# A change to a kernel

A Trainium2 kernel in Tile. Each change is traced through the code before it is run; then its result is given, and at the end why.

## The inputs

From the reference program:

~~~python
D_MODEL = 1024
BATCH = 1
SEQ = 1024
DEPTH = 1
DEC_BATCH = 1
DEC_SEQ = 32
PAST_LEN = 2048
CHUNK = 64
N_MEM = 256
EPS = 1e-6
A_HEADS = 4
A_HEAD_DIM = 128
A_WIDTH = A_HEADS * A_HEAD_DIM
B_WIDTH = D_MODEL
B_BLOCKS = 16
B_BLOCK_DIM = B_WIDTH // B_BLOCKS
CONV_W = 4
LRU_C = 8.0
C_HEADS = 4
C_HEAD_DIM = 128
C_WIDTH = C_HEADS * C_HEAD_DIM
N_BRANCH = 3
IN_COLS = 4 * A_WIDTH + 2 * B_WIDTH + 2 * C_WIDTH + N_BRANCH * D_MODEL
kernel_name = 'hybrid_hgrn2_rglru_memxattn_stream_step'
_drawn_inputs = setup_inputs
def setup_inputs(seed: int = 0) -> dict:
    key = jax.random.key(seed)
    ks = jax.random.split(key, 32)
    f32 = jnp.float32
    def nrm(k, shape, s):
        return jax.random.normal(k, shape, f32) * s
    u = jax.random.uniform(ks[19], (DEPTH, B_WIDTH), f32, 0.9, 0.999)
    sg = u ** (1.0 / LRU_C)
    return {
        'x_prompt': nrm(ks[0], (BATCH, SEQ, D_MODEL), 1.0),
        'x_sample': nrm(ks[1], (DEC_BATCH, DEC_SEQ, D_MODEL), 1.0),
        'mem_prompt': nrm(ks[2], (BATCH, N_MEM, D_MODEL), 1.0),
        'cache_mem_k': nrm(ks[3], (DEPTH, DEC_BATCH, N_MEM, C_HEADS, C_HEAD_DIM), 1.0),
        'cache_mem_v': nrm(ks[4], (DEPTH, DEC_BATCH, N_MEM, C_HEADS, C_HEAD_DIM), 1.0),
        'state_hgrn': nrm(ks[5], (DEPTH, DEC_BATCH, A_HEADS, A_HEAD_DIM, A_HEAD_DIM), 0.5),
        'state_conv': nrm(ks[6], (DEPTH, DEC_BATCH, CONV_W - 1, B_WIDTH), 1.0),
        'state_lru': nrm(ks[7], (DEPTH, DEC_BATCH, B_WIDTH), 0.5),
        'g_mix': 1.0 + nrm(ks[8], (DEPTH, D_MODEL), 0.05),
        'w_in': nrm(ks[9], (DEPTH, D_MODEL, IN_COLS), D_MODEL ** -0.5),
        'lb_logits': nrm(ks[10], (DEPTH + 1, A_WIDTH), 0.1),
        'g_a_out': 1.0 + nrm(ks[11], (DEPTH, A_WIDTH), 0.05),
        'w_a_down': nrm(ks[12], (DEPTH, A_WIDTH, D_MODEL), A_WIDTH ** -0.5),
        'w_conv': nrm(ks[13], (DEPTH, CONV_W, B_WIDTH), CONV_W ** -0.5),
        'b_conv': nrm(ks[14], (DEPTH, B_WIDTH), 0.01),
        'w_lru_r': nrm(ks[15], (DEPTH, B_BLOCKS, B_BLOCK_DIM, B_BLOCK_DIM), B_BLOCK_DIM ** -0.5),
        'b_lru_r': nrm(ks[16], (DEPTH, B_WIDTH), 0.01),
        'w_lru_i': nrm(ks[17], (DEPTH, B_BLOCKS, B_BLOCK_DIM, B_BLOCK_DIM), B_BLOCK_DIM ** -0.5),
        'b_lru_i': nrm(ks[18], (DEPTH, B_WIDTH), 0.01),
        'lru_lambda': jnp.log(sg) - jnp.log1p(-sg),
        'w_b_down': nrm(ks[20], (DEPTH, B_WIDTH, D_MODEL), B_WIDTH ** -0.5),
        'g_mem': 1.0 + nrm(ks[21], (DEPTH, D_MODEL), 0.05),
        'w_mem_k': nrm(ks[22], (DEPTH, D_MODEL, C_WIDTH), D_MODEL ** -0.5),
        'w_mem_v': nrm(ks[23], (DEPTH, D_MODEL, C_WIDTH), D_MODEL ** -0.5),
        'w_c_down': nrm(ks[24], (DEPTH, C_WIDTH, D_MODEL), C_WIDTH ** -0.5),
        'w_out': nrm(ks[25], (DEPTH, D_MODEL, D_MODEL), D_MODEL ** -0.5),
        'g_final': 1.0 + nrm(ks[26], (D_MODEL,), 0.05),
    }
def setup_inputs(seed=0):
    import zlib
    import numpy as np
    out = dict(_drawn_inputs(seed))
    spreads = {}
    factors = {'g_a_out': 3.702, 'b_lru_r': 21.387, 'b_lru_i': 8.0, 'cache_mem_k': 3.472}
    for name, (base, spread) in spreads.items():
        noise = np.random.default_rng([zlib.crc32(name.encode()), seed]).standard_normal(out[name].shape)
        drawn = base * np.exp(spread * noise) if base else spread * noise
        out[name] = jnp.asarray(drawn.astype(out[name].dtype))
    for name, factor in factors.items():
        out[name] = (out[name] * factor).astype(out[name].dtype)
    return out
~~~

## The kernel

This version passes the check below.

~~~python
from contextlib import ExitStack
import concourse.bass as bass
import concourse.tile as tile
from concourse import mybir
from concourse._compat import with_exitstack
F32 = mybir.dt.float32
F32R = mybir.dt.float32r
U32 = mybir.dt.uint32
AF = mybir.ActivationFunctionType
OP = mybir.AluOpType
AX = mybir.AxisListType
PS = bass.MemoryType.PSUM
D = 1024
NSMP = 32
GN = (384, 384, 288)
EPS = 1e-6
V_BCONV, V_BR, V_BI, V_LAM, V_WC, V_SC, V_SL, V_LB, V_GA = 0, 8, 16, 24, 32, 64, 88, 96, 104
NV = 108
C_QA, C_FA, C_VA, C_GA, C_XB, C_GB, C_QC, C_GC, C_ZA, C_ZB, C_ZC = (
    0, 512, 1024, 1536, 2048, 3072, 4096, 4608, 5120, 6144, 7168)
T_BUFS, T2_BUFS = 45, 24
@with_exitstack
def kernel_body(ctx: ExitStack, tc: tile.TileContext, I, O):
    nc = tc.nc
    const = ctx.enter_context(tc.tile_pool(name="const", bufs=1))
    hpool = ctx.enter_context(tc.tile_pool(name="hT", bufs=1))
    wpool = ctx.enter_context(tc.tile_pool(name="w", bufs=2))
    kvp = ctx.enter_context(tc.tile_pool(name="kv", bufs=6))
    small = ctx.enter_context(tc.tile_pool(name="small", bufs=6))
    dense = ctx.enter_context(tc.tile_pool(name="dense", bufs=3, space=PS))
    aux = ctx.enter_context(tc.tile_pool(name="aux", bufs=5, space=PS))
    ctx.enter_context(tc.manual_schedule())
    def copy_r(out, in_):
        nc.scalar.activation(out, in_, AF.Copy)
    def sub_r(out, a, hi, eng=None):
        (eng or nc.vector).tensor_tensor(out, a, hi.bitcast(F32), op=OP.subtract)
    def split(hi, lo, x, eng=None):
        copy_r(hi, x)
        sub_r(lo, x, hi, eng)
    def mms(ps, pairs):
        n = len(pairs)
        out = []
        for i, (ah, al, bh, bl) in enumerate(pairs):
            out.append((ps, ah, bh, i == 0, False))
            out.append((ps, ah, bl, False, False))
            out.append((ps, al, bh, False, i == n - 1))
        return out
    def issue(ms):
        for ps, a, b, st, sp in ms:
            nc.tensor.matmul(ps, a, b, start=st, stop=sp)
    def mm3(ps, pairs):
        issue(mms(ps, pairs))
    def abank(name):
        return aux.tile([128, 512], F32, tag="a", name=name)
    def dbank(name):
        return dense.tile([128, 512], F32, tag="d", name=name)
    slow, fast = [], []
    def advance(lst):
        for g in list(lst):
            try:
                next(g)
            except StopIteration:
                lst.remove(g)
    def start(gen, quick=False):
        (fast if quick else slow).append(gen)
    def slot(ms, after=None):
        if len(ms) > 12:
            h = len(ms) // 2
            issue(ms[:h])
            advance(fast)
            issue(ms[h:])
        else:
            issue(ms)
        advance(fast)
        advance(slow)
        if after is not None:
            after()
    loaded, prepped = {}, {}
    wtiles = []
    def wload(n):
        if n >= len(wtiles) or n in loaded:
            return
        src, r0, kt, c0 = wtiles[n]
        raw = wpool.tile([128, 8, 128], F32, tag="raw", name="wraw")
        nc.sync.dma_start(raw[:, :kt, :], src[r0:r0 + kt * 128, c0:c0 + 128].rearrange("(k p) c -> p k c", p=128))
        loaded[n] = raw
    def wprep(n, eng=None):
        if n >= len(wtiles) or n in prepped:
            return
        wload(n)
        raw = loaded.pop(n)
        kt = wtiles[n][2]
        hi = wpool.tile([128, 8, 128], F32R, tag="hi", name="whi")
        lo = wpool.tile([128, 8, 128], F32R, tag="lo", name="wlo")
        split(hi[:, :kt, :], lo[:, :kt, :], raw[:, :kt, :], eng)
        loaded[n] = None
        prepped[n] = (hi, lo)
        wload(n + 1)
        wload(n + 2)
    wcur = [0]
    def wtile(slots, eng=None):
        n = wcur[0]
        wcur[0] += 1
        wprep(n, eng)
        w = prepped[n]
        for i, (mk, after) in enumerate(slots):
            def then(i=i, after=after):
                if i == 0:
                    wprep(n + 1, eng)
                if after is not None:
                    after()
            slot(mk(w), then)
    ident = const.tile([128, 128], F32, name="ident")
    neghalf = const.tile([128, 1], F32, name="neghalf")
    nc.gpsimd.memset(neghalf, -0.5)
    nc.gpsimd.memset(ident, 1.0)
    nc.gpsimd.affine_select(ident, ident, pattern=[[1, 128]], compare_op=OP.is_equal, fill=0.0,
                            base=0, channel_multiplier=-1)
    def rsqrt(ss, n, scale):
        v = small.tile([128, 1], F32, tag="rsv", name="rsv")
        r = small.tile([128, 1], F32, tag="rsr", name="rsr")
        nc.gpsimd.tensor_scalar(v[:n], ss[:n], scale, EPS, op0=OP.mult, op1=OP.add)
        nc.gpsimd.tensor_tensor(r[:n], v[:n], neghalf[:n], op=OP.pow)
        return r
    w_in = I["w_in"][0]
    for wname in ("w_mem_k", "w_mem_v"):
        for j in range(4):
            wtiles.append((I[wname][0], 0, 8, j * 128))
    def plan_b(i):
        wtiles.append((w_in, 0, 8, C_XB + i * 128))
        wtiles.append((w_in, 0, 8, C_GB + i * 128))
    def plan_down(src, r0, zoff, ahead):
        if zoff is not None:
            for it in range(ahead):
                wtiles.append((w_in, 0, 8, zoff + it * 128))
        for it in range(8):
            if zoff is not None and it + ahead < 8:
                wtiles.append((w_in, 0, 8, zoff + (it + ahead) * 128))
            wtiles.append((src, r0, 4, it * 128))
    AH_B, AH_A, AH_C = 3, 3, 3
    for i in range(5):
        plan_b(i)
    plan_down(I["w_b_down"][0], 0, None, 0)
    for i in range(5, 8):
        plan_b(i)
    plan_down(I["w_b_down"][0], 512, C_ZB, AH_B)
    for j in range(4):
        for c in (C_FA, C_VA, C_QA, C_GA):
            wtiles.append((w_in, 0, 8, c + j * 128))
    plan_down(I["w_a_down"][0], 0, C_ZA, AH_A)
    for j in range(4):
        for c in (C_GC, C_QC):
            wtiles.append((w_in, 0, 8, c + j * 128))
    plan_down(I["w_c_down"][0], 0, C_ZC, AH_C)
    hh = [hpool.tile([128, 8, GN[g]], F32R, name=f"hh{g}") for g in range(3)]
    hl = [hpool.tile([128, 8, GN[g]], F32R, name=f"hl{g}") for g in range(3)]
    kvt = [kvp.tile([128, 3, 128], F32, tag="t", name=f"kvt{i}") for i in range(6)]
    def kv(u):
        return kvt[u // 3][:, u % 3, :]
    VT = const.tile([128, NV], F32, name="VT")
    sneg = const.tile([128, 8], F32, name="sneg")
    spos = const.tile([128, 8], F32, name="spos")
    lb = const.tile([128, 4], F32, name="lb")
    oml = const.tile([128, 4], F32, name="oml")
    def vcol(i):
        return VT[:, i:i + 1]
    with tc.tile_pool(name="ph0", bufs=3, reuse_waits="tile") as ph0:
        def bcast(src, name):
            t = ph0.tile([128, D], F32, tag=name, bufs=1, name=name)
            nc.sync.dma_start(t, bass.AP(tensor=src.tensor, offset=src.offset, ap=[[0, 128], [1, D]]))
            return t
        gts = {}
        xsrc = [I["x_prompt"][0, t * 128:(t + 1) * 128, :] for t in range(8)] + [I["x_sample"][0]]
        jobs = [(I["mem_prompt"][0, t * 128:(t + 1) * 128, :], 128, "gm", hh[2], hl[2], t * 128) for t in range(2)]
        jobs += [(xsrc[t], 128 if t < 8 else NSMP, "gx", hh[t // 3], hl[t // 3], (t % 3) * 128) for t in range(9)]
        xts, hts, rss, pts = {}, {}, {}, {}
        def n_load(s):
            src, n = jobs[s][0], jobs[s][1]
            xts[s] = ph0.tile([128, D], F32, tag="xt", name="xt")
            nc.sync.dma_start(xts[s][:n], src)
        def n_sq(s):
            n = jobs[s][1]
            ht = hts[s] = ph0.tile([128, D], F32, tag="ht", name="ht")
            ss = small.tile([128, 1], F32, tag="ss", name="ss")
            nc.scalar.activation(ht[:n], xts[s][:n], AF.Square, scale=1.0 / 32.0, accum_out=ss[:n])
            rss[s] = rsqrt(ss, n, 1.0)
        def n_mul(s):
            n = jobs[s][1]
            nc.vector.scalar_tensor_tensor(hts[s][:n], xts[s][:n], rss[s][:n], gts[jobs[s][2]][:n],
                                           op0=OP.mult, op1=OP.mult)
        def n_tr(s):
            n = jobs[s][1]
            pts[s] = []
            for q in range(2):
                pt = abank("pt").rearrange("p (k c) -> p k c", c=128)
                for kk in range(4):
                    k = q * 4 + kk
                    nc.tensor.transpose(pt[:, kk, :n], hts[s][:n, k * 128:(k + 1) * 128], ident[:n, :n])
                pts[s].append(pt)
        def n_out(s):
            _, n, _, dh, dl, off = jobs[s]
            for q in range(2):
                pt = pts[s][q]
                a, b = dh[:, q * 4:q * 4 + 4, off:off + n], dl[:, q * 4:q * 4 + 4, off:off + n]
                copy_r(a, pt[:, :, :n])
                sub_r(b, pt[:, :, :n], a)
        warm = ph0.tile([128, 1], F32, bufs=1, name="warm")
        nc.scalar.activation(warm, neghalf, AF.Square)
        n_load(0)
        gts["gm"] = bcast(I["g_mem"], "gm")
        n_load(1)
        wload(0)
        n_load(2)
        gts["gx"] = bcast(I["g_mix"], "gx")
        wload(1)
        nj = len(jobs)
        def norm_step(s):
            if s < nj:
                n_sq(s)
            if 0 <= s - 1 < nj:
                n_mul(s - 1)
                n_tr(s - 1)
            if 2 <= s + 2 < nj and s >= 1:
                n_load(s + 2)
            if 0 <= s - 2 < nj:
                n_out(s - 2)
        vt = ph0.tile([NV, 128], F32, bufs=1, name="vt")
        def load_vecs():
            for r, s in ((V_BCONV, I["b_conv"][0]), (V_BR, I["b_lru_r"][0]), (V_BI, I["b_lru_i"][0]),
                         (V_LAM, I["lru_lambda"][0]), (V_SL, I["state_lru"][0, 0]), (V_GA, I["g_a_out"][0])):
                nc.sync.dma_start(vt[r:r + s.shape[0] // 128, :], s.rearrange("(r c) -> r c", c=128))
            nc.sync.dma_start(vt[V_WC:V_WC + 32, :], I["w_conv"][0].rearrange("j (r c) -> (j r) c", c=128))
            nc.sync.dma_start(vt[V_SC:V_SC + 24, :], I["state_conv"][0, 0].rearrange("j (r c) -> (j r) c", c=128))
            nc.sync.dma_start(vt[V_LB:V_LB + 8, :], I["lb_logits"].rearrange("j (r c) -> (j r) c", c=128))
        def vec_consts():
            pt = abank("ptvec")
            nc.tensor.transpose(pt[:, :NV], vt, ident[:NV, :NV])
            nc.vector.tensor_copy(VT, pt[:, :NV])
            yield
            lam = VT[:, V_LAM:V_LAM + 8]
            ab, e, q, q2, acc, mx = (ph0.tile([128, 8], F32, bufs=1, name=f"tq{i}") for i in range(6))
            l0, l1 = VT[:, V_LB:V_LB + 4], VT[:, V_LB + 4:V_LB + 8]
            t0, t1, m4 = (ph0.tile([128, 4], F32, bufs=1, name=f"tl{i}") for i in range(3))
            nc.vector.tensor_scalar(ab, lam, -1.0, None, op0=OP.mult)
            nc.vector.tensor_scalar(mx, ab, 0.0, None, op0=OP.max)
            nc.vector.tensor_tensor(ab, ab, lam, op=OP.max)
            nc.vector.tensor_tensor(m4, l0, l1, op=OP.max)
            nc.vector.tensor_tensor(t0, l0, m4, op=OP.subtract)
            nc.vector.tensor_tensor(t1, l1, m4, op=OP.subtract)
            yield
            nc.scalar.activation(e, ab, AF.Exp, scale=-1.0)
            nc.scalar.activation(t0, t0, AF.Exp)
            nc.scalar.activation(t1, t1, AF.Exp)
            yield
            nc.vector.tensor_tensor(t1, t0, t1, op=OP.add)
            nc.vector.reciprocal(t1, t1)
            nc.vector.tensor_tensor(lb, t0, t1, op=OP.mult)
            nc.vector.tensor_scalar(oml, lb, -1.0, 1.0, op0=OP.mult, op1=OP.add)
            nc.vector.tensor_scalar(q, e, 2.0, None, op0=OP.add)
            nc.vector.reciprocal(q, q)
            nc.vector.tensor_tensor(q, q, e, op=OP.mult)
            nc.vector.tensor_tensor(q2, q, q, op=OP.mult)
            nc.vector.memset(acc, 1.0 / 15.0)
            for c in (13, 11, 9, 7, 5, 3, 1):
                nc.vector.tensor_tensor(acc, acc, q2, op=OP.mult)
                nc.vector.tensor_scalar(acc, acc, 1.0 / c, None, op0=OP.add)
            nc.vector.tensor_tensor(acc, acc, q, op=OP.mult)
            nc.vector.scalar_tensor_tensor(acc, acc, 2.0, mx, op0=OP.mult, op1=OP.add)
            nc.vector.tensor_scalar(spos, acc, 8.0, None, op0=OP.mult)
            nc.vector.tensor_scalar(sneg, acc, -8.0, None, op0=OP.mult)
        def mem_evac(which, j, ps):
            cm = ph0.tile([128, 2, 128], F32, tag="cm", name="cm")
            nc.scalar.activation(cm, ps[:, :256].rearrange("p (a b) -> p a b", b=128), AF.Copy)
            yield
            pt = abank("ptm").rearrange("p (k c) -> p k c", c=128)
            for h in range(2):
                nc.tensor.transpose(pt[:, h, :], cm[:, h, :], ident)
            om = ph0.tile([128, 2, 128], F32, tag="om", name="om")
            nc.vector.tensor_copy(om, pt[:, 0:2, :])
            for h in range(2):
                nc.gpsimd.tensor_copy(kv(j * 4 + which * 2 + h), (cm if which == 0 else om)[:, h, :])
            yield
            nc.sync.dma_start(O[5 + which][0, 0, :, j, :].rearrange("(a p) d -> p a d", p=128), om)
        for s in range(4):
            norm_step(s)
        wprep(0)
        load_vecs()
        def feed():
            for s in range(4, 10):
                norm_step(s)
                yield
        start(feed())
        for n in range(8):
            which, j = divmod(n, 4)
            ps = dbank("psmem")
            def mk(w, ps=ps):
                return mms(ps[:, :256], [(w[0][:, k, :], w[1][:, k, :], hh[2][:, k, :256], hl[2][:, k, :256])
                                         for k in range(8)])
            if n == 3:
                start(vec_consts())
            wtile([(mk, lambda which=which, j=j, ps=ps: start(mem_evac(which, j, ps)))],
                  nc.gpsimd if n % 2 else None)
        pre = {}
        w = prepped[wcur[0]]
        for g in range(2):
            ps = pre[g] = dbank("psxb")[:, :GN[g]]
            mm3(ps, [(w[0][:, k, :], w[1][:, k, :], hh[g][:, k, :], hl[g][:, k, :]) for k in range(8)])
            if g == 0:
                norm_step(10)
                advance(slow)
        norm_step(11)
        norm_step(12)
        while slow:
            advance(slow)
    tp = ctx.enter_context(tc.tile_pool(name="t", bufs=1, reuse_waits="tile"))
    phase = ExitStack()
    def next_phase(name, bufs):
        phase.close()
        return phase.enter_context(tc.tile_pool(name=name, bufs=bufs, reuse_waits="tile"))
    def T(g, name, dt=F32):
        if g < 2:
            return tp.tile([128, 384], dt, tag="t", bufs=T_BUFS, name=name)
        return tp.tile([128, 288], dt, tag="t2", bufs=T2_BUFS, name=name)
    def inproj_slots(name, out, after=None):
        r = []
        for g in range(3):
            def mk(w, g=g):
                if g in pre:
                    out[name, g] = pre.pop(g)
                    return []
                ps = dbank(name)[:, :GN[g]]
                out[name, g] = ps
                return mms(ps, [(w[0][:, k, :], w[1][:, k, :], hh[g][:, k, :], hl[g][:, k, :]) for k in range(8)])
            r.append((mk, (lambda g=g: after(g)) if after else None))
        return r
    def prod_split(x, g):
        ph, pl = T(g, "ph", F32R), T(g, "pl", F32R)
        split(ph, pl, x)
        return ph, pl
    bp = next_phase("bp", 1)
    ST = const.tile([128, 64], F32, name="ST")
    stv = ST.rearrange("p (r i) -> p i r", i=8)
    scv = VT[:, V_SC:V_SC + 24].rearrange("p (j r) -> p r j", r=8)
    graw = [bp.tile([128, 128], F32, name=f"graw{i}") for i in range(2)]
    for t in graw:
        nc.gpsimd.memset(t, 0.0)
    def gate_load(i):
        if i < 8:
            for t, nm in ((0, "w_lru_r"), (1, "w_lru_i")):
                for b in range(2):
                    s = slice(b * 64, b * 64 + 64)
                    nc.sync.dma_start(graw[t][s, s], I[nm][0, 2 * i + b])
    gate_load(0)
    merged = [[None] * 3 for _ in range(8)]
    prods_b = {}
    def branch_b(i):
        R = {}
        xc, xh, xl, pr, pi, r, ig, th, sg, gw = {}, {}, {}, {}, {}, {}, {}, {}, {}, []
        prev = [None]
        def evac_x(g):
            ps, npr = R["psxb", g], (384 if g < 2 else 256)
            xbp = bp.tile([128, 388], F32, tag="xbp", bufs=2, name="xbp")
            xc[g] = T(g, "xc")
            nc.scalar.activation(xc[g], ps, AF.Identity, scale=vcol(V_WC + 24 + i), bias=vcol(V_BCONV + i))
            nc.scalar.activation(xbp[:, 3:3 + npr], ps[:, :npr], AF.Copy)
            if g == 0:
                nc.gpsimd.memset(xbp[:, 0:3], 0.0)
            else:
                nc.gpsimd.tensor_copy(xbp[:, 0:3], prev[0][:, 384:387])
            segs = [(0, 0, npr)]
            if g == 2:
                nc.scalar.activation(xbp[:, 262:294], ps[:, 256:288], AF.Copy)
                nc.gpsimd.tensor_copy(xbp[:, 259:262], scv[:, i, :])
                segs.append((259, 256, 32))
                nc.gpsimd.tensor_copy(stv[:, i, 0:3], xbp[:, 256:259])
                nc.gpsimd.tensor_copy(stv[:, i, 4:7], xbp[:, 291:294])
            prev[0] = xbp
            for j in range(3):
                for si, so, sn in segs:
                    nc.vector.scalar_tensor_tensor(xc[g][:, so:so + sn], xbp[:, si + j:si + j + sn],
                                                   vcol(V_WC + j * 8 + i), xc[g][:, so:so + sn],
                                                   op0=OP.mult, op1=OP.add)
        def splitx(g):
            xh[g], xl[g] = T(g, "xh", F32R), T(g, "xl", F32R)
            split(xh[g], xl[g], xc[g])
        def gates(g):
            n = GN[g]
            pr[g], pi[g] = abank("pr")[:, :n], abank("pi")[:, :n]
            mm3(pr[g], [(gw[0][0], gw[0][1], xh[g], xl[g])])
            mm3(pi[g], [(gw[1][0], gw[1][1], xh[g], xl[g])])
        def sigs(g):
            r[g], ig[g], th[g] = T(g, "r"), T(g, "ig"), T(g, "th")
            nc.scalar.activation(r[g], pr[g], AF.Sigmoid, bias=vcol(V_BR + i))
            nc.scalar.activation(ig[g], pi[g], AF.Sigmoid, bias=vcol(V_BI + i))
            nc.scalar.activation(th[g], r[g], AF.Tanh, scale=spos[:, i:i + 1])
            nc.gpsimd.tensor_tensor(ig[g], ig[g], xc[g], op=OP.mult)
        def evac_g(g):
            sg[g] = T(g, "sgb")
            nc.scalar.activation(sg[g], R["psgb", g], AF.Sigmoid)
            nc.vector.tensor_tensor(sg[g], sg[g], R["psgb", g], op=OP.mult)
        def chain():
            for t in range(2):
                gh = bp.tile([128, 128], F32R, tag=f"gh{t}", name="gh")
                gl = bp.tile([128, 128], F32R, tag=f"gl{t}", name="gl")
                split(gh, gl, graw[t])
                gw.append((gh, gl))
            gate_load(i + 1)
            evac_x(0)
            yield
            splitx(0)
            evac_x(1)
            yield
            gates(0)
            splitx(1)
            evac_x(2)
            yield
            sigs(0)
            gates(1)
            splitx(2)
            evac_g(0)
            yield
            sigs(1)
            gates(2)
            evac_g(1)
            yield
            sigs(2)
            evac_g(2)
            yield
            for g in range(3):
                nc.scalar.activation(r[g], r[g], AF.Exp, scale=sneg[:, i:i + 1])
                nc.gpsimd.tensor_tensor(xc[g], r[g], r[g], op=OP.mult)
                nc.vector.scalar_tensor_tensor(th[g], xc[g], 1.0, th[g], op0=OP.add, op1=OP.mult)
            yield
            hprev = 0.0
            for g in range(3):
                nc.scalar.activation(th[g], th[g], AF.Sqrt)
                if g == 0:
                    nc.gpsimd.memset(th[g][:, 0:1], 1.0)
                nc.vector.tensor_tensor(ig[g], ig[g], th[g], op=OP.mult)
                hs, a, u, npr = xc[g], r[g], ig[g], (384 if g < 2 else 256)
                nc.vector.tensor_tensor_scan(hs[:, :npr], a[:, :npr], u[:, :npr], hprev, op0=OP.mult, op1=OP.add)
                hprev = hs[:, npr - 1:npr]
                if g == 2:
                    nc.vector.tensor_tensor_scan(hs[:, 256:288], a[:, 256:288], u[:, 256:288], vcol(V_SL + i),
                                                 op0=OP.mult, op1=OP.add)
                    nc.gpsimd.tensor_copy(ST[:, 24 + i:25 + i], hs[:, 255:256])
                    nc.gpsimd.tensor_copy(ST[:, 56 + i:57 + i], hs[:, 287:288])
            yield
            out = []
            for g in range(3):
                nc.vector.tensor_tensor(sg[g], sg[g], xc[g], op=OP.mult)
                out.append(prod_split(sg[g], g))
            prods_b[i] = out
        wtile(inproj_slots("psxb", R, lambda g: start_now(chain()) if g == 0 else None))
        wtile(inproj_slots("psgb", R))
    def start_now(gen):
        next(gen)
        start(gen)
    nlo = [0]
    def down(prods, zoff, mode, ahead, fp=None):
        zs = {}
        def ztile(it):
            R = {}
            zs[it] = {}
            def after(g):
                s = zs[it][g] = T(g, "sz")
                nc.scalar.activation(s, R["psz", g], AF.Sigmoid)
            wtile(inproj_slots("psz", R, after))
        def evac(it, g, ps):
            if mode == "first":
                m = merged[it][g] = T(g, "m")
                nc.scalar.activation(m, ps, AF.Copy)
                return
            m, z = merged[it][g], zs[it][g]
            if mode == "second":
                nc.vector.tensor_tensor(m, m, ps, op=OP.add)
                nc.gpsimd.tensor_tensor(m, m, z, op=OP.mult)
                return
            nc.vector.tensor_tensor(z, z, ps, op=OP.mult)
            if mode == "mid":
                nc.gpsimd.tensor_tensor(m, m, z, op=OP.add)
                return
            nc.vector.tensor_tensor(m, m, z, op=OP.add)
            ph = T(g, "mhi", F32R)
            if nlo[0] < 12 and not (g < 2 and it % 2):
                pl = (kvp if nlo[0] % 2 else fp).tile([128, 384], F32R, tag="t", name="mlo")[:, :GN[g]]
                nlo[0] += 1
            else:
                pl = T(g, "mlo", F32R)
            split(ph, pl, m)
            merged[it][g] = (ph, pl)
        if zoff is not None:
            for it in range(ahead):
                ztile(it)
        if fp is not None:
            assert not slow and not fast, (slow, fast)
            fp = fp()
        for it in range(8):
            if zoff is not None and it + ahead < 8:
                ztile(it + ahead)
            if mode == "last" and it + ahead == 8:
                start(wout_prep())
            slots = []
            for g in range(3):
                box = {}
                def mk(w, g=g, box=box):
                    ps = box["ps"] = dbank("psdn")[:, :GN[g]]
                    return mms(ps, [(w[0][:, k, :], w[1][:, k, :], prods[k][g][0], prods[k][g][1]) for k in range(4)])
                slots.append((mk, lambda it=it, g=g, box=box: evac(it, g, box["ps"])))
            wtile(slots)
    for i in range(5):
        branch_b(i)
    down([prods_b[i] for i in range(4)], None, "first", 0)
    for i in range(5, 8):
        branch_b(i)
    so = const.tile([64, 128], F32, name="so")
    def state_out():
        for _ in range(5):
            yield
        pt = abank("ptst")
        nc.tensor.transpose(pt[:64, :128], ST, ident)
        nc.vector.tensor_copy(so, pt[:64, :128])
        yield
        for r0, nr, dst in ((0, 24, O[3][0, 0].rearrange("j (r c) -> (j r) c", c=128)),
                            (24, 8, O[4][0, 0].rearrange("(r c) -> r c", c=128)),
                            (32, 24, O[8][0, 0].rearrange("j (r c) -> (j r) c", c=128)),
                            (56, 8, O[9][0, 0].rearrange("(r c) -> r c", c=128))):
            nc.sync.dma_start(dst, so[r0:r0 + nr, :])
    start(state_out())
    class Lazy:
        def __init__(self, f):
            self.f = f
        def __getitem__(self, k):
            return self.f(k)
    down(Lazy(lambda k: prods_b[4 + k]), C_ZB, "second", AH_B)
    ap = next_phase("ap", 2)
    bd = ap.tile([128, 128], F32, bufs=1, name="bd")
    nc.gpsimd.memset(bd, 1.0)
    nc.gpsimd.affine_select(bd, bd, pattern=[[1, 128]], compare_op=OP.is_ge, fill=0.0,
                            base=0, channel_multiplier=-1)
    nc.gpsimd.memset(bd[0:64, 64:128], 0.0)
    attm = [ap.tile([128, 128], F32, bufs=1, name=f"attm{i}") for i in range(2)]
    for t in attm:
        nc.gpsimd.memset(t, 0.0)
    rm = ap.tile([128, 384], F32, bufs=1, name="rm")
    nc.gpsimd.memset(rm, 1.0)
    nc.gpsimd.memset(rm.rearrange("p (c t) -> p c t", t=64)[:, :, 0:1], 0.0)
    natt = [0]
    prods_a = {}
    def branch_a(j):
        R = {}
        f, lf, b, eb, kg, kd, va, qg, sg, el = {}, {}, {}, {}, {}, {}, {}, {}, {}, {}
        vs = ap.tile([32, 128], F32, tag="vs", name="vs")
        S0 = ap.tile([128, 128], F32, tag="S0", bufs=1, name="S0")
        def c64(t, g):
            nf = 6 if g < 2 else 4
            return t[:, :nf * 64].rearrange("p (c t) -> p c t", t=64), nf
        def ev_va(g):
            vT = T(g, "vT")
            nc.scalar.activation(vT, R["psva", g], AF.Copy)
            va[g] = vT
        def tr_va(g):
            n, vT = GN[g], va[g]
            pt = abank("ptv")
            for c in range(0, n, 128):
                m = min(128, n - c)
                nc.tensor.transpose(pt[:m, c:c + 128], vT[:, c:c + m], ident)
            v = va[g] = T(g, "v")
            w = min(n, 384) if g < 2 else 256
            nc.vector.tensor_copy(v[:, :w], pt[:, :w])
            if g == 2:
                nc.vector.tensor_copy(vs, pt[:32, 256:384])
        def ev_qa(g):
            q = qg[g] = T(g, "q")
            nc.scalar.activation(q, R["psqa", g], AF.Sigmoid)
            nc.vector.tensor_tensor(q, q, R["psqa", g], op=OP.mult)
            nc.vector.tensor_tensor(q, q, eb[g], op=OP.mult)
        def ev_ga(g):
            s = sg[g] = T(g, "sga")
            nc.scalar.activation(s, R["psga", g], AF.Sigmoid)
            nc.vector.tensor_tensor(s, s, R["psga", g], op=OP.mult)
        def chain():
            nc.sync.dma_start(S0, I["state_hgrn"][0, 0, j])
            for g in range(3):
                f[g] = T(g, "f")
                nc.scalar.activation(f[g], R["psfa", g], AF.Sigmoid)
                nc.vector.tensor_scalar(f[g], f[g], oml[:, j:j + 1], lb[:, j:j + 1], op0=OP.mult, op1=OP.add)
                if g < 2:
                    yield
            yield
            for g in range(3):
                lf[g], b[g] = T(g, "lf"), T(g, "b")
                nc.scalar.activation(lf[g], f[g], AF.Ln)
                nc.vector.tensor_tensor_scan(b[g], rm[:, :GN[g]], lf[g], 0.0, op0=OP.mult, op1=OP.add)
                nc.gpsimd.tensor_scalar(f[g], f[g], -1.0, 1.0, op0=OP.mult, op1=OP.add)
            ev_va(0)
            yield
            for g in range(3):
                eb[g], kg[g] = T(g, "eb"), T(g, "kg")
                nc.scalar.activation(eb[g], b[g], AF.Exp)
                nc.scalar.activation(kg[g], b[g], AF.Exp, scale=-1.0)
                bv, nf = c64(b[g], g)
                lv, _ = c64(lf[g], g)
                nc.vector.tensor_tensor(lv, bv[:, :, 63:64].to_broadcast([128, nf, 64]), bv, op=OP.subtract)
                if g == 2:
                    nc.vector.tensor_scalar(lf[g][:, 256:288], b[g][:, 256:288], -1.0, b[g][:, 287:288],
                                            op0=OP.mult, op1=OP.add)
            tr_va(0)
            ev_va(1)
            yield
            for g in range(3):
                kd[g] = lf[g]
                nc.scalar.activation(kd[g], lf[g], AF.Exp)
                ev, nf = c64(eb[g], g)
                el[g] = small.tile([128, 8], F32, tag="el", bufs=6, name="el")
                nc.gpsimd.tensor_copy(el[g][:, :nf], ev[:, :, 63])
                if g == 2:
                    nc.gpsimd.tensor_copy(el[g][:, 4:5], eb[g][:, 287:288])
                nc.vector.tensor_tensor(kg[g], kg[g], f[g], op=OP.mult)
                nc.gpsimd.tensor_tensor(kd[g], kd[g], f[g], op=OP.mult)
            tr_va(1)
            ev_va(2)
            yield
            tr_va(2)
            ev_qa(0)
            yield
            start(hgrn(), True)
            ev_qa(1)
            yield
            ev_qa(2)
            yield
            for g in range(3):
                ev_ga(g)
                yield
        def hgrn():
            qg2, kd2, elp, on = {}, {}, {}, {}
            def prep(g):
                npair = 3 if g < 2 else 2
                w = npair * 128
                qg2[g], kd2[g] = T(g, "qg2"), T(g, "kd2")
                v4 = lambda t: t[:, :w].rearrange("p (c h t) -> p c h t", h=2, t=64)
                eh = el[g][:, :2 * npair].rearrange("p (c h) -> p c h", h=2)
                bc = lambda h: eh[:, :, h:h + 1].to_broadcast([128, npair, 64])
                nc.gpsimd.tensor_scalar(v4(kd2[g])[:, :, 1, :], v4(kd[g])[:, :, 1, :], 1.0, 0.0, op0=OP.mult, op1=OP.add)
                nc.gpsimd.tensor_tensor(v4(kd2[g])[:, :, 0, :], v4(kd[g])[:, :, 0, :], bc(1), op=OP.mult)
                nc.gpsimd.tensor_scalar(v4(qg2[g])[:, :, 0, :], v4(qg[g])[:, :, 0, :], 1.0, 0.0, op0=OP.mult, op1=OP.add)
                nc.gpsimd.tensor_tensor(v4(qg2[g])[:, :, 1, :], v4(qg[g])[:, :, 1, :], bc(0), op=OP.mult)
                elp[g] = small.tile([128, 4], F32, tag="elp", name="elp")
                nc.gpsimd.tensor_tensor(elp[g][:, :npair], eh[:, :, 0], eh[:, :, 1], op=OP.mult)
            units = [(g, c) for g in range(3) for c in range(3)]
            nu = len(units)
            pu, po, at, kt, rs, Ss = {}, {}, {}, {}, {}, {-1: None}
            def geo(u):
                g, c = units[u]
                smp = g == 2 and c == 2
                return g, c, smp, (32 if smp else 128), slice(c * 128, c * 128 + (32 if smp else 128))
            def u0(u):
                g, c, smp, m, sl = geo(u)
                p = pu[u] = abank("pu")
                nc.tensor.matmul(p[:m, 0:m], kg[g][:, sl], qg[g][:, sl], start=True, stop=True)
                if not smp:
                    c0 = c * 128
                    nc.tensor.matmul(p[0:64, 128:192], kd[g][:, c0:c0 + 64], qg[g][:, c0 + 64:c0 + 128],
                                     start=True, stop=True)
                nc.tensor.transpose(p[:m, 192:320], kd[g][:, sl] if smp else kd2[g][:, sl], ident)
            def u1(u):
                g, c, smp, m, sl = geo(u)
                a = at[u] = attm[u % 2]
                nc.vector.copy_predicated(a[:m, :m], bd[:m, :m].bitcast(U32), pu[u][:m, 0:m])
                if not smp:
                    nc.vector.tensor_copy(a[0:64, 64:128], pu[u][0:64, 128:192])
                kt[u] = ap.tile([128, 128], F32, tag="kt", name="kt")
                nc.scalar.activation(kt[u][:m], pu[u][:m, 192:320], AF.Copy)
            def u2(u):
                g, c, smp, m, sl = geo(u)
                vv = vs if smp else va[g][:, sl]
                S = S0 if smp else Ss[u - 1]
                po[u] = abank("po")
                nc.tensor.matmul(pu[u][:, 320:448], kt[u][:m], vv, start=True, stop=True)
                nc.tensor.matmul(po[u][:m, 0:128], at[u][:m, :m], vv, start=True, stop=(S is None))
                if S is not None:
                    nc.tensor.matmul(po[u][:m, 0:128], qg[g][:, sl] if smp else qg2[g][:, sl], S,
                                     start=False, stop=True)
            def u3(u):
                g, c, smp, m, sl = geo(u)
                S = S0 if smp else Ss[u - 1]
                Sn = Ss[u] = ap.tile([128, 128], F32, tag="S", bufs=3, name="S")
                if S is None:
                    nc.vector.tensor_copy(Sn, pu[u][:, 320:448])
                else:
                    dec = el[g][:, 4:5] if smp else elp[g][:, c:c + 1]
                    nc.vector.scalar_tensor_tensor(Sn, S, dec, pu[u][:, 320:448], op0=OP.mult, op1=OP.add)
                if smp:
                    nc.sync.dma_start(O[7][0, 0, j], Sn)
                elif u == 7:
                    nc.sync.dma_start(O[2][0, 0, j], Sn)
                sq = ap.tile([128, 128], F32, tag="sq", bufs=1, name="sq")
                ss = small.tile([128, 1], F32, tag="ss", name="ss")
                nc.scalar.activation(sq[:m], po[u][:m, 0:128], AF.Square, accum_out=ss[:m])
                rs[u] = rsqrt(ss, m, 1.0 / 128.0)
            def u4(u):
                g, c, smp, m, sl = geo(u)
                if c == 0:
                    on[g] = T(0, "on")
                nc.vector.tensor_scalar(on[g][:m, c * 128:c * 128 + 128], po[u][:m, 0:128], rs[u][:m], None, op0=OP.mult)
            def fin(g):
                n = GN[g]
                pot = abank("pot")
                for c in range(3):
                    m = 32 if (g == 2 and c == 2) else 128
                    nc.tensor.transpose(pot[:, c * 128:c * 128 + m], on[g][:m, c * 128:c * 128 + 128], ident[:m, :m])
                s = sg[g]
                nc.vector.scalar_tensor_tensor(s, pot[:, :n], vcol(V_GA + j), s, op0=OP.mult, op1=OP.mult)
                prods_a[j][g] = prod_split(s, g)
            prods_a[j] = {}
            prep(0)
            yield
            yield
            for t in range(nu + 4):
                if t < nu:
                    u0(t)
                if 0 <= t - 1 < nu:
                    u2(t - 1)
                if 0 <= t - 2 < nu:
                    u4(t - 2)
                if 0 <= t - 1 < nu:
                    u3(t - 1)
                if t < nu:
                    u1(t)
                if t in (1, 3):
                    prep((t + 1) // 2)
                if t >= 5 and (t - 5) % 3 == 0:
                    fin((t - 5) // 3)
                yield
        wtile(inproj_slots("psfa", R, lambda g: start_now(chain()) if g == 0 else None))
        wtile(inproj_slots("psva", R))
        wtile(inproj_slots("psqa", R))
        wtile(inproj_slots("psga", R))
    for j in range(4):
        branch_a(j)
    down(Lazy(lambda k: prods_a[k]), C_ZA, "mid", AH_A)
    scl = 128.0 ** -0.5
    cp = next_phase("cp", 1)
    prods_c = {}
    def branch_c(j):
        R, q, sg, W = {}, {}, {}, {}
        def ev_gc(g):
            s = sg[g] = T(g, "sgc")
            nc.scalar.activation(s, R["psgc", g], AF.Tanh, scale=0.5)
            nc.vector.scalar_tensor_tensor(s, s, 1.0, R["psgc", g], op0=OP.add, op1=OP.mult)
        def ev_qc(g):
            q[g] = (T(g, "qh", F32R), T(g, "ql", F32R))
            split(q[g][0], q[g][1], R["psqc", g])
            if g == 2:
                W["qs"] = cp.tile([128, 32], F32, tag="qsm", name="qsm")
                nc.vector.tensor_copy(W["qs"], R["psqc", 2][:, 256:288])
        def kvsplit(w):
            h = cp.tile([128, 2, 128], F32R, tag=f"m{w}h", name="mh")
            l = cp.tile([128, 2, 128], F32R, tag=f"m{w}l", name="ml")
            for u in range(2):
                split(h[:, u], l[:, u], kv(j * 4 + w * 2 + u))
            W[w] = (h.rearrange("p a d -> p (a d)"), l.rearrange("p a d -> p (a d)"))
        def chain():
            W["ck"] = cp.tile([128, 2, 128], F32, tag="ck", name="ck")
            nc.sync.dma_start(W["ck"], I["cache_mem_k"][0, 0, :, j, :].rearrange("(a p) d -> p a d", p=128))
            for g in range(3):
                ev_gc(g)
                if g == 2:
                    kvsplit(0)
                yield
            ptc = abank("ptc")
            for a in range(2):
                nc.tensor.transpose(ptc[:, a * 128:(a + 1) * 128], W["ck"][:, a, :], ident)
            ev_qc(0)
            W["ckt"] = cp.tile([128, 256], F32, tag="ckt", name="ckt")
            nc.vector.tensor_copy(W["ckt"], ptc[:, :256])
            yield
            start(attn())
            ev_qc(1)
            yield
            W["cv"] = cp.tile([128, 2, 128], F32, tag="cv", name="cv")
            nc.sync.dma_start(W["cv"], I["cache_mem_v"][0, 0, :, j, :].rearrange("(a p) d -> p a d", p=128))
            kvsplit(1)
            ev_qc(2)
            yield
        def attn():
            prods_c[j] = {}
            ex, prt, po = {}, {}, {}
            def units(g):
                return [(c * 128, 128) for c in range(3 if g < 2 else 2)] + ([(256, 32)] if g == 2 else [])
            def scores(g):
                pa, pb = abank("pssa"), abank("pssb")
                reg = [pa[:, 0:256], pa[:, 256:512], pb[:, 0:256]]
                for i, (c0, m) in enumerate(units(g)):
                    ps = reg[i]
                    if m == 128:
                        mm3(ps, [(q[g][0][:, c0:c0 + 128], q[g][1][:, c0:c0 + 128], W[0][0], W[0][1])])
                    else:
                        nc.tensor.matmul(ps[:m], W["qs"], W["ckt"], start=True, stop=True)
                for i, (c0, m) in enumerate(units(g)):
                    mx = small.tile([128, 1], F32, tag="mx", name="mx")
                    nc.vector.reduce_max(mx[:m], reg[i][:m], axis=AX.X)
                    nb = small.tile([128, 1], F32, tag="nb", name="nb")
                    nc.gpsimd.tensor_scalar(nb[:m], mx[:m], -scl, None, op0=OP.mult)
                    ex[g, i] = cp.tile([128, 256], F32, tag="ex", bufs=3, name="ex")
                    sm = small.tile([128, 1], F32, tag="sm", name="sm")
                    nc.scalar.activation(ex[g, i][:m], reg[i][:m], AF.Exp, scale=scl, bias=nb[:m], accum_out=sm[:m])
                    ex[g, i, "s"] = sm
            def scale_(g):
                for i, (c0, m) in enumerate(units(g)):
                    ri = small.tile([128, 1], F32, tag="ri", name="ri")
                    nc.vector.reciprocal(ri[:m], ex[g, i, "s"][:m])
                    nc.vector.tensor_scalar(ex[g, i][:m], ex[g, i][:m], ri[:m], None, op0=OP.mult)
            def trans(g):
                npr = 384 if g < 2 else 256
                prt[g] = []
                for a in range(2):
                    pt = abank("ptp")
                    for i, (c0, m) in enumerate(units(g)):
                        nc.tensor.transpose(pt[:, c0:c0 + m], ex[g, i][:m, a * 128:(a + 1) * 128], ident[:m, :m])
                    h_, l_ = T(g, "prh", F32R), T(g, "prl", F32R)
                    split(h_[:, :npr], l_[:, :npr], pt[:, :npr])
                    if g == 2:
                        W["pr", a] = cp.tile([128, 32], F32, tag=f"prs{a}", name="prs")
                        nc.vector.tensor_copy(W["pr", a], pt[:, 256:288])
                    prt[g].append((h_[:, :npr], l_[:, :npr]))
            def pv(g):
                npr = 384 if g < 2 else 256
                po[g] = abank("poc")
                mm3(po[g][:, :npr], [(W[1][0][:, a * 128:a * 128 + 128], W[1][1][:, a * 128:a * 128 + 128],
                                      prt[g][a][0], prt[g][a][1]) for a in range(2)])
                if g == 2:
                    for a in range(2):
                        nc.tensor.matmul(po[g][:, 256:288], W["cv"][:, a, :], W["pr", a], start=(a == 0), stop=(a == 1))
                s = sg[g]
                nc.vector.scalar_tensor_tensor(s, s, 0.5, po[g][:, :GN[g]], op0=OP.mult, op1=OP.mult)
                prods_c[j][g] = prod_split(s, g)
            scores(0)
            yield
            scale_(0)
            trans(0)
            yield
            pv(0)
            scores(1)
            yield
            scale_(1)
            trans(1)
            yield
            pv(1)
            scores(2)
            yield
            scale_(2)
            trans(2)
            yield
            pv(2)
        wtile(inproj_slots("psgc", R, lambda g: start_now(chain()) if g == 0 else None))
        wtile(inproj_slots("psqc", R))
    for j in range(4):
        branch_c(j)
    wo_at = [(c // 3, (c % 3) * 128) if c < 6 else (2, (c - 6) * 128) for c in range(8)]
    xs = [I["x_prompt"][0, t * 128:(t + 1) * 128, :] for t in range(8)] + [I["x_sample"][0]]
    os_ = [O[0][0, t * 128:(t + 1) * 128, :] for t in range(8)] + [O[1][0]]
    xf = {}
    G = {}
    def wout_prep():
        raws = {}
        def ld(c):
            if c < 8:
                raws[c] = wpool.tile([128, 8, 128], F32, tag="raw", name="wraw")
                nc.sync.dma_start(raws[c], I["w_out"][0, :, c * 128:(c + 1) * 128].rearrange("(k p) c -> p k c", p=128))
        ld(0)
        ld(1)
        yield
        for c in range(8):
            g, o = wo_at[c]
            split(hh[g][:, :, o:o + 128], hl[g][:, :, o:o + 128], raws[c])
            ld(c + 2)
            yield
    def xload(t):
        if t < 9:
            n = 128 if t < 8 else NSMP
            xf[t] = wpool.tile([128, D], F32, tag="raw", name="xf")
            nc.sync.dma_start(xf[t][:n], xs[t])
    down(Lazy(lambda k: prods_c[k]), C_ZC, "last", AH_C, lambda: next_phase("fp", 6))
    while slow or fast:
        advance(fast)
        advance(slow)
    gf = wpool.tile([128, D], F32, tag="hi", name="gf")
    s_ = I["g_final"]
    nc.sync.dma_start(gf, bass.AP(tensor=s_.tensor, offset=s_.offset, ap=[[0, 128], [1, D]]))
    xload(0)
    xload(1)
    nsp = ((0, 0, 384), (1, 384, 384), (2, 768, 256))
    for t in range(9):
        n = 128 if t < 8 else NSMP
        g, o = t // 3, (t % 3) * 128
        x = xf[t]
        y = wpool.tile([128, D], F32, tag="lo", name="yf")
        s3 = small.tile([128, 3], F32, tag="s3", name="s3")
        for gi, c0, cn in nsp:
            ps = dbank("psout")
            ms = mms(ps[:n, :cn], [(merged[k][g][0][:, o:o + n], merged[k][g][1][:, o:o + n],
                                    hh[gi][:, k, :cn], hl[gi][:, k, :cn]) for k in range(8)])
            def after(ps=ps, c0=c0, cn=cn, gi=gi, n=n, x=x, y=y, s3=s3):
                nc.vector.tensor_tensor(x[:n, c0:c0 + cn], x[:n, c0:c0 + cn], ps[:n, :cn], op=OP.add)
                nc.scalar.activation(y[:n, c0:c0 + cn], x[:n, c0:c0 + cn], AF.Square, scale=1.0 / 32.0,
                                     accum_out=s3[:n, gi:gi + 1])
            slot(ms, after)
        def fin(t=t, n=n, x=x, y=y, s3=s3):
            ss = small.tile([128, 1], F32, tag="ss", name="ss")
            nc.gpsimd.tensor_tensor(ss[:n], s3[:n, 0:1], s3[:n, 1:2], op=OP.add)
            nc.gpsimd.tensor_tensor(ss[:n], ss[:n], s3[:n, 2:3], op=OP.add)
            rs = rsqrt(ss, n, 1.0)
            nc.vector.scalar_tensor_tensor(y[:n], x[:n], rs[:n], gf[:n], op0=OP.mult, op1=OP.mult)
            nc.sync.dma_start(os_[t], y[:n])
            xload(t + 2)
        fin()
    phase.close()
_INS = ['x_prompt', 'x_sample', 'mem_prompt', 'cache_mem_k', 'cache_mem_v', 'state_hgrn', 'state_conv', 'state_lru',
        'g_mix', 'w_in', 'lb_logits', 'g_a_out', 'w_a_down', 'w_conv', 'b_conv', 'w_lru_r', 'b_lru_r', 'w_lru_i',
        'b_lru_i', 'lru_lambda', 'w_b_down', 'g_mem', 'w_mem_k', 'w_mem_v', 'w_c_down', 'w_out', 'g_final']
_OUTS = [(1, 1024, 1024), (1, 32, 1024), (1, 1, 4, 128, 128), (1, 1, 3, 1024), (1, 1, 1024), (1, 1, 256, 4, 128),
         (1, 1, 256, 4, 128), (1, 1, 4, 128, 128), (1, 1, 3, 1024), (1, 1, 1024)]
def kernel(**inputs):
    import numpy as _np
    import concourse.bacc as _bacc
    from concourse.bass_utils import run_bass_kernel_spmd as _run
    nc = _bacc.Bacc("TRN2", target_bir_lowering=False, num_devices=1)
    arrays, ins = {}, {}
    for name in _INS:
        a = _np.ascontiguousarray(inputs[name])
        arrays[f"in_{name}"] = a
        ins[name] = nc.dram_tensor(f"in_{name}", a.shape, mybir.dt.from_np(a.dtype), kind="ExternalInput").ap()
    outs = [nc.dram_tensor(f"out_{i}", s, F32, kind="ExternalOutput").ap() for i, s in enumerate(_OUTS)]
    with tile.TileContext(nc) as tc:
        kernel_body(tc, ins, outs)
    r = _run(nc, [arrays], core_ids=[0])
    return tuple(r.results[0][f"out_{i}"] for i in range(len(_OUTS)))
~~~

## The check

Each version is built for the chip and then run in the instruction-level simulator with its race detector on. The run must end, and the outputs must be finite and agree with the reference within bounds. A version can fail by a data race, a semaphore race, a deadlock, NaN or inf, wrong values, a read of memory that it has not written, or a refusal by the build. The simulator fills memory that was never written with NaN and refuses most reads of bytes that still belong to an earlier tile. Tile gives a tile its slot at its first write; tiles of one tag take their slots in the order in which the code first writes them, while other ready work may be reordered; a deadlock over slots is found when the kernel is built.

## Change 1, to the kernel above

~~~diff
--- before.py
+++ after.py
@@ -55,6 +55,7 @@
     def dbank(name):
         return dense.tile([128, 512], F32, tag="d", name=name)
     slow, fast = [], []
+    par = [0]
     def advance(lst):
         for g in list(lst):
             try:
@@ -72,7 +73,9 @@
         else:
             issue(ms)
         advance(fast)
-        advance(slow)
+        par[0] = (par[0] + 1) % 2 if len(ms) == 12 else 0
+        if par[0] == 0:
+            advance(slow)
         if after is not None:
             after()
     loaded, prepped = {}, {}
@@ -137,7 +140,7 @@
             if zoff is not None and it + ahead < 8:
                 wtiles.append((w_in, 0, 8, zoff + (it + ahead) * 128))
             wtiles.append((src, r0, 4, it * 128))
-    AH_B, AH_A, AH_C = 3, 3, 3
+    AH_B, AH_A, AH_C = 3, 3, 4
     for i in range(5):
         plan_b(i)
     plan_down(I["w_b_down"][0], 0, None, 0)
@@ -410,21 +413,21 @@
             splitx(0)
             evac_x(1)
             yield
-            gates(0)
             splitx(1)
             evac_x(2)
             yield
-            sigs(0)
-            gates(1)
+            gates(0)
             splitx(2)
             evac_g(0)
-            yield
+            sigs(0)
+            yield
+            gates(1)
+            evac_g(1)
             sigs(1)
+            yield
             gates(2)
-            evac_g(1)
-            yield
+            evac_g(2)
             sigs(2)
-            evac_g(2)
             yield
             for g in range(3):
                 nc.scalar.activation(r[g], r[g], AF.Exp, scale=sneg[:, i:i + 1])
@@ -480,7 +483,7 @@
             if mode == "mid":
                 nc.gpsimd.tensor_tensor(m, m, z, op=OP.add)
                 return
-            nc.vector.tensor_tensor(m, m, z, op=OP.add)
+            nc.gpsimd.tensor_tensor(m, m, z, op=OP.add)
             ph = T(g, "mhi", F32R)
             if nlo[0] < 12 and not (g < 2 and it % 2):
                 pl = (kvp if nlo[0] % 2 else fp).tile([128, 384], F32R, tag="t", name="mlo")[:, :GN[g]]
@@ -499,7 +502,7 @@
             if zoff is not None and it + ahead < 8:
                 ztile(it + ahead)
             if mode == "last" and it + ahead == 8:
-                start(wout_prep())
+                start(wout_prep(), True)
             slots = []
             for g in range(3):
                 box = {}
@@ -835,24 +838,16 @@
                 s = sg[g]
                 nc.vector.scalar_tensor_tensor(s, s, 0.5, po[g][:, :GN[g]], op0=OP.mult, op1=OP.mult)
                 prods_c[j][g] = prod_split(s, g)
-            scores(0)
-            yield
-            scale_(0)
-            trans(0)
-            yield
-            pv(0)
-            scores(1)
-            yield
-            scale_(1)
-            trans(1)
-            yield
-            pv(1)
-            scores(2)
-            yield
-            scale_(2)
-            trans(2)
-            yield
-            pv(2)
+            for t in range(8):
+                if t in (2, 4, 6):
+                    trans(t // 2 - 1)
+                if t in (3, 5, 7):
+                    pv(t // 2 - 1)
+                if t in (0, 2, 4):
+                    scores(t // 2)
+                    scale_(t // 2)
+                if t < 7:
+                    yield
         wtile(inproj_slots("psgc", R, lambda g: start_now(chain()) if g == 0 else None))
         wtile(inproj_slots("psqc", R))
     for j in range(4):
@@ -873,7 +868,7 @@
         yield
         for c in range(8):
             g, o = wo_at[c]
-            split(hh[g][:, :, o:o + 128], hl[g][:, :, o:o + 128], raws[c])
+            split(hh[g][:, :, o:o + 128], hl[g][:, :, o:o + 128], raws[c], nc.gpsimd if c % 2 else None)
             ld(c + 2)
             yield
     def xload(t):
~~~

### Trace

1. The diff, in order.
 - `par`/`slot`: `slow` advances on every second slot when `len(ms) == 12`; other lengths reset `par` and advance.
 - `AH_C` 3→4: order of `wtiles`, count of live `sz` tiles, the step at which `wout_prep` starts.
 - `branch_b.chain`: `gates(g)` moves into the step of `sigs(g)`; touches `pr`, `pi`, `xh`, `xl`.
 - `evac`, mode "last": `m + z` moves to gpsimd.
 - `wout_prep` joins `fast`; its odd columns subtract on gpsimd.
 - `attn`: seven steps become eight; `scale_` follows `scores`; `trans` comes two steps later.

2. Slot lengths. An `inproj` slot has 8 pairs, so 24 matmuls; a down slot has 4 pairs, so 12; a `pre` slot has 0. Only down slots are thinned. Does a consumer now run ahead of a producer? `branch_b(4)` starts its chain at its slot 0 and takes steps 2 to 6 in slots 1 to 5. In the "first" down, steps 7, 8 and 9 fall on it0 s1, it1 s0 and it1 s2. That down reads only `prods_b[0..3]`, and chain 3 took its step 9 in branch 4, slot 2. `prods_b[4]` is first read in the second down. The order holds.

3. T slots while that chain lingers: at it1 s2, `t` holds 16 products, at most 4 merged, at most 10 chain tiles and 4 new products, at most 34 of `T_BUFS` 45.

4. `chain` in `branch_b`. Step 4 runs at psgb s0 and reads `R["psgb", 0]`, which `mk` has just set; steps 5 and 6 meet groups 1 and 2 likewise. `gates(0)` comes after `splitx(0)`, and `sigs(0)` after `gates(0)` in the same step. `gates(2)` reads `gw` at slot 5, before the next branch splits into `gh0`/`gh1` at its slot 0. Two aux banks per step, of five, are read at once. Nothing is read early.

5. `attn` by hand. t=0: `scores(0)`, `scale_(0)`. t=2: `trans(0)`, then `scores(1)`, `scale_(1)`. t=3: `pv(0)`. t=6: `trans(2)`. t=7: `pv(2)`. Tag `ex` has 3 buffers; `trans(0)` is written before `scores(1)`, so the three are freed first. `W["pr", a]` is written at t=6 and read at t=7.

6. Branches overlap by one step more. The chain starts `attn` at psqc s1, so t=0 runs at psqc s2 and t=7 at slot 1 of the branch after next, or of the z tiles: corrected, t=1 falls on the next branch's s0, t=6 on its s5, and t=7 on the slot after that. The next chain's step 6, at s5, writes `cv` and `m1h`/`m1l` (one buffer each) while the old `pv(2)`, written one slot later, still reads the old ones. Is that a cycle? The new writes wait for the old `pv(2)`. That needs `prt`, made by `trans(2)` earlier in the same slot (the older generator comes first in `slow`), and one aux bank. `pssa`/`pssb` of the new branch hold two, and the `ptp` banks are drained by copies coded before `kvsplit(1)`. So `pv(2)` can run even with ScalarE and VectorE stopped at the new split.

7. `assert not slow and not fast`. Branch 3's attention takes t=0 at psqc s2 and needs 7 more slots; four z tiles give 12 slots of 24 matmuls, each advancing `slow`. The assertion is met.

8. T slots in the last down, tag `t`. Before it0: 16 merged + 16 products + 8 `sz` = 40; `ztile(4)` makes 42. In `evac`, z dies at the add, before `ph` is written; m dies at the split. After it0: 14 + 2 + 16 + 8 = 40. After it1 (odd, `pl` from T): 12 + 6 + 16 + 8 = 42. After it2: 10 + 8 + 16 + 8 = 42. it3: `ztile(7)` gives 44; z goes, 43; `ph` and `pl`, 45; m goes, 44. Group 1 peaks at 45 again. From it4 no z is added, and the peak is lower. It fits `T_BUFS` exactly. Tag `t2`: 8 + 8 + 5 = 21 of 24, with `pl` from `kvp`/`fp` until twelve are used.

9. New operands on gpsimd. `m`, `z`, `raws[c]`, `hh`, `hl` are all SBUF; the Trainium skill's PSUM page bars GpSimd from PSUM, and none of these is there. `wprep` already subtracts into F32R on gpsimd. DVE writes z and Pool reads it; Tile orders that pair.

10. `wout_prep` overwriting `hh`. The last reader is `ztile(7)`, issued at it3; the generator starts at it4, so the overwrite carries an ordinary WAR dependency. Then column c is written at it4 s1 and later, and the final projection reads after the drain loop.

11. The `raw` tag, two buffers. With `AH_C` 4 the tail of `wtiles` is z7, d3, d4, d5, d6, d7. At the start of it4, d4 is prepared and d5, d6 hold both slots. The first writes then run: ld0, ld1 (fast, it4 s0), d7 (from `wprep(d5)`), ld2 (s1), ld3 (s2), ld4 (it5 s0). In the passing order d6 and d7 were already loaded, so no weight load came behind ld0.

12. Is there a cycle? ld0 takes d5's slot after its split; column 0 frees it for ld1; column 1 frees it for d7. ld2 then needs d6's slot, freed by the split in `wprep(d6)` at it5 s0. Column 2's `copy_r` on ScalarE is written just before that split. If ScalarE kept strict code order, column 2 would wait for ld2, ld2 for d6's split, and that split for column 2: a hang.

13. Only tiles of one tag keep their code order; other ready work may be reordered. d6's split needs its raw data (loaded), a `hi` and a `lo` slot (freed by d4's matmuls at it4) and nothing from `w_out`. It is ready while column 2 is not, so it can be placed first. After that ld2 gets a slot, and ld3 follows when column 2 or d7 frees one; d7's split needs only d5's matmuls. The dependency graph has no cycle. What `tc.manual_schedule()` fixes beyond this is not printed, and the Trainium skill does not say.

14. Weighing. Values are unchanged apart from where a subtraction or an add runs. The T count is full but not over. The riskiest new access is ld2 into `raw` behind d7, closed by d6's split being ready independently of column 2. A pass is forecast; if it fails, a slot deadlock over `raw` is the likeliest way.

Verdict before the run: it passes the check (chance of passing: 60 in 100).

### Result

The version deadlocked.

~~~text
DeadlockException: Deadlock detected!
Tile wraw_11272 (needed by I-11273, InstDMACopy from kernel.py::865) is waiting for a slot of tag 'raw' of pool 'w' (bufs=2); all of that tag's slots are held by wraw_11182, wraw_11249.
If the tiles on a line above must be live at the same time, raise bufs= for their tag or give some of them another tag.
  line 930, in kernel: with tile.TileContext(nc) as tc:
~~~

## Trying a fix

Step 12 found it, and step 13's reordering did not rescue it. `wraw_11272` is likely column 2's raw tile, with `wraw_11182` d6's and `wraw_11249` d7's. `AH_C` 4 set it off by starting `wout_prep` at it4. Starting at it5 puts both weight loads ahead of ld0.

~~~diff
--- before.py
+++ after.py
@@ -502,5 +502,5 @@
             if zoff is not None and it + ahead < 8:
                 ztile(it + ahead)
-            if mode == "last" and it + ahead == 8:
+            if mode == "last" and it + ahead == 9:
                 start(wout_prep(), True)
             slots = []
~~~

At it5, d6 and d7 hold the `raw` slots. The split of d6 frees one for ld0, column 0 frees it for ld1, and column 1 for ld2, so column 2 no longer waits for a later weight split. Eight slots remain after the first step, enough for eight columns. `ztile` timing and the T peak of 45 stay as they were. A fault in the final projection that the deadlock hid is the remaining risk, and a smaller one. Chance of passing: 85 in 100.

The patched version passed the check.

The pass confirms that starting `wout_prep` at `it` 5 removes the cycle; it does not show the scheduler's order directly, and the patched version was not run on a chip. The fault is cured, not silenced. The patch gives up the one-step-earlier start of the `w_out` loads, and keeps `AH_C` 4 and `start(wout_prep(), True)`. The `AH_C` line, which also sets that start, is another place to mend.

## Why change 1 failed

The deciding rule is that an engine keeps code order here. `slot` calls `advance(fast)` before `after()`, so column 2's `copy_r` is written ahead of d6's split on ScalarE, and its subtract ahead of d6's on VectorE. The message fits such an order; `tc.manual_schedule()` is its likely source. Before the change, each `ld(n)` took a slot freed by a split written before column n.

On a chip. The build stops while the instructions are being ordered, so no program exists and nothing reaches a chip.

The trace in hindsight. Step 13 went wrong. It dropped the cycle of step 12 on the assumption that d6's split "can be placed first" because it is ready sooner. The scheduler's freedom to reorder within one engine was taken as granted, although `ctx.enter_context(tc.manual_schedule())` is printed and points the other way. Step 6 had shown its own cycle harmless with ScalarE and VectorE stopped in code order; the same test in step 13 fails.

Comparing the two start points would also have shown it: step 11 noted that in the passing order no weight load came behind ld0. Step 13's "The dependency graph has no cycle" counted data and slot edges but left out engine order, and step 14 repeated the error. Its fallback, a slot deadlock over `raw`, was right. The T count of step 8 was not contradicted: the patched version keeps `AH_C` 4 and passes with it.

To carry over. When a change moves one user of a shared tag against another, list that tag's first writes in code order. Where each engine keeps code order, check that the work that frees a slot is not written, on its engine, behind an instruction that waits, directly or through other work, for the new tile of that slot.
